# A change to a kernel

A Trainium2 kernel in Tile. Each change is traced through the code before it is run; then its result is given, and at the end why.

## The inputs

From the reference program:

~~~python
D_MODEL = 1024
BATCH = 1
SEQ = 512
DEPTH = 1
CTX_LEN = 256
GRID_W = 64
EPS = 1e-6
POOL_WINDOWS = (2, 4, 8, 16)
POOL_WIDTH = D_MODEL // 2
POOL_GROUP = POOL_WIDTH // len(POOL_WINDOWS)
RET_HEADS = 4
RET_DK = 128
RET_DV = 256
RET_CHUNK = 128
ROPE_BASE = 10000.0
QK_WIDTH = RET_HEADS * RET_DK
V_WIDTH = RET_HEADS * RET_DV
OFF_POOL = 0
OFF_Q = OFF_POOL + POOL_WIDTH
OFF_K = OFF_Q + QK_WIDTH
OFF_V = OFF_K + QK_WIDTH
OFF_G = OFF_V + V_WIDTH
OFF_MERGE = OFF_G + V_WIDTH
IN_WIDTH = OFF_MERGE + 2 * D_MODEL
PEER_HEADS = 8
PEER_NKEYS = 128
PEER_EXPERTS = PEER_NKEYS * PEER_NKEYS
PEER_TOPK = 16
PEER_DQ = 256
PEER_BLOCK = 128
kernel_name = "hybrid_pool_retention_peer_dit"
_drawn_inputs = setup_inputs
def setup_inputs(seed: int = 0) -> dict:
    key = jax.random.key(seed)
    ks = jax.random.split(key, 24)
    f32 = jnp.float32
    D = D_MODEL
    def nrm(k, shape, s):
        return jax.random.normal(k, shape, f32) * s
    base_logit = jnp.log(2.0 ** (5.0 + jnp.arange(RET_HEADS, dtype=f32)) - 1.0)
    return {
        'x': nrm(ks[0], (BATCH, SEQ, D), 1.0),
        'c': nrm(ks[1], (BATCH, D), 1.0),
        'ctx': nrm(ks[2], (BATCH, CTX_LEN, D), 1.0),
        'c_ctx': nrm(ks[3], (D,), 1.0),
        'ada_w': nrm(ks[4], (DEPTH, D, 6 * D), 0.5 * D ** -0.5),
        'ada_b': nrm(ks[5], (DEPTH, 6 * D), 0.02),
        'norm_mix_g': 1.0 + nrm(ks[6], (DEPTH, D), 0.02),
        'norm_ffn_g': 1.0 + nrm(ks[7], (DEPTH, D), 0.02),
        'w_in': nrm(ks[8], (DEPTH, D, IN_WIDTH), D ** -0.5),
        'pool_w': nrm(ks[9], (DEPTH, len(POOL_WINDOWS), POOL_GROUP, POOL_GROUP), POOL_GROUP ** -0.5),
        'pool_scale': 1.0 + nrm(ks[10], (DEPTH, POOL_WIDTH), 0.1),
        'pool_out': nrm(ks[11], (DEPTH, POOL_WIDTH, D), POOL_WIDTH ** -0.5),
        'ret_decay': base_logit[None, None, :] + nrm(ks[12], (DEPTH, 2, RET_HEADS), 0.1),
        'ret_norm_g': 1.0 + nrm(ks[13], (DEPTH, V_WIDTH), 0.02),
        'ret_out': nrm(ks[14], (DEPTH, V_WIDTH, D), V_WIDTH ** -0.5),
        'w_out': nrm(ks[15], (DEPTH, D, D), D ** -0.5),
        'peer_wq': nrm(ks[16], (DEPTH, D, PEER_HEADS * PEER_DQ), D ** -0.5),
        'peer_keys': nrm(ks[17], (DEPTH, PEER_HEADS, 2, PEER_NKEYS, PEER_DQ // 2), (PEER_DQ // 2) ** -0.5),
        'peer_u': nrm(ks[18], (DEPTH, PEER_EXPERTS, D), D ** -0.5),
        'peer_v': nrm(ks[19], (DEPTH, PEER_EXPERTS, D), 0.5),
        'final_g': 1.0 + nrm(ks[20], (D,), 0.02),
    }
def setup_inputs(seed=0):
    import zlib
    import numpy as np
    out = dict(_drawn_inputs(seed))
    spreads = {}
    factors = {'norm_mix_g': 6.316,
     'norm_ffn_g': 35.544,
     'pool_scale': 2.943,
     'ret_norm_g': 23.492,
     'final_g': 8.745}
    for name, (base, spread) in spreads.items():
        noise = np.random.default_rng([zlib.crc32(name.encode()), seed]).standard_normal(out[name].shape)
        drawn = base * np.exp(spread * noise) if base else spread * noise
        out[name] = __import__('jax').numpy.asarray(drawn.astype(out[name].dtype))
    for name, factor in factors.items():
        out[name] = (out[name] * factor).astype(out[name].dtype)
    return out
~~~

## The kernel

This version passes the check below. Parts that the changes do not touch are left out, as marked.

~~~python
from contextlib import ExitStack
from itertools import islice
import numpy as np
import concourse.bacc as bacc
import concourse.bass as bass
import concourse.tile as tile
from concourse import bass_utils, mybir
F32 = mybir.dt.float32
F32R = mybir.dt.float32r
I32 = mybir.dt.int32
U32 = mybir.dt.uint32
AF = mybir.ActivationFunctionType
ALU = mybir.AluOpType
AX = mybir.AxisListType
F16 = mybir.dt.float16
PSUM = bass.MemoryType.PSUM
P = 128
D = 1024
KC = D // P
T = 512
TB = T // P
C = 256
EPS = 1e-6
WINDOWS = (2, 4, 8, 16)
HEADS = 4
DV = 256
PH = 8
TOPK = 16
NB = 3
NUV = 6
MG = 8
NG = 2
GSCALE = 32768.0
NRAW = 3
NH = 2
AHEAD = 31
JE = 121
LATE = 118
LAST = 4
GATHER = 10
LAG = 2
CREDIT = 1.2
NT = 16
NI = 4
QU = 4
CAND = [(0, 1, 16), (1, 1, 8), (2, 2, 5), (4, 4, 3), (8, 8, 1)]
NCAND = sum(n * w for _, n, w in CAND)
NC = -(-NCAND // NI) * NI
K_REL = 0
K_RELC = K_REL + 896
K_COS = K_RELC + 640
K_SIN = K_COS + 512
K_CNT = K_SIN + 512
K_IOTA = K_CNT + 4 * 512
K_ID = K_IOTA + 128
K_END = K_ID + 128
def shape_constants():
    k = np.zeros((P, K_END), np.float32)
    p = np.arange(P, dtype=np.float32)[:, None]
    k[:, K_REL:K_REL + 896] = np.arange(896, dtype=np.float32)[None] - 384 - p
    k[:, K_RELC:K_RELC + 640] = np.arange(640, dtype=np.float32)[None] - 128 - p
    quarter = 32
    inv = (np.float32(10000.0) ** (-np.arange(quarter, dtype=np.float32) / np.float32(quarter))).astype(np.float32)
    row = np.repeat(np.arange(8, dtype=np.float32), 64)
    col = np.tile(np.arange(64, dtype=np.float32), 8)
    ang = np.concatenate([row[:, None] * inv, col[:, None] * inv], axis=-1).T
    cos, sin = np.cos(ang), np.sin(ang)
    k[:, K_COS:K_COS + 512] = np.concatenate([cos, cos], 0)
    k[:, K_SIN:K_SIN + 512] = np.concatenate([sin, -sin], 0)
    t = np.arange(T)
    for g, w in enumerate(WINDOWS):
        lo = np.clip(t - w // 2, 0, T)
        hi = np.clip(t + w - w // 2, 0, T)
        k[:, K_CNT + g * 512:K_CNT + (g + 1) * 512] = (1.0 / (hi - lo)).astype(np.float32)[None]
    k[:, K_IOTA:K_IOTA + 128] = np.arange(128, dtype=np.float32)[None]
    k[:, K_ID:K_ID + 128] = np.eye(P, dtype=np.float32)
    return k
def layout(x, c, ctx, c_ctx, ada_w, ada_b, norm_mix_g, norm_ffn_g, w_in, pool_w, pool_scale, pool_out,
           ret_decay, ret_norm_g, ret_out, w_out, peer_wq, peer_keys, peer_u, peer_v, final_g):
    def col(a):
        return np.asarray(a).reshape(-1, P).T
    def groups(w):
        w = np.asarray(w)
        kc = w.shape[0] // P
        return np.ascontiguousarray(w.reshape(kc, P, -1, 256).transpose(2, 1, 0, 3))
    a = {}
    a["x"] = np.ascontiguousarray(np.asarray(x)[0])
    a["ctx"] = np.ascontiguousarray(np.asarray(ctx)[0])
    aw = np.asarray(ada_w)[0]
    a["ada0"] = np.ascontiguousarray(aw[:, 1024:2048].reshape(2, 4, P, 4, 256).transpose(3, 0, 2, 1, 4)).reshape(8, P, D)
    a["ada1"] = np.concatenate([aw[:, :1024].T, aw[:, 2048:].T]).reshape(40, P, D)
    a["crow"] = np.concatenate([np.asarray(c).reshape(1, D), np.asarray(c_ctx).reshape(1, D)], axis=1)
    a["cols"] = np.ascontiguousarray(np.concatenate([
        np.stack([col(np.asarray(c)[0]), col(c_ctx)], -1).reshape(P, 16),
        col(np.asarray(ada_b)[0]), col(np.asarray(norm_mix_g)[0]), col(np.asarray(norm_ffn_g)[0]),
        col(np.asarray(pool_scale)[0]), col(np.asarray(ret_norm_g)[0])], 1).astype(np.float32))
    a["decay"] = np.ascontiguousarray(np.asarray(ret_decay)[0].reshape(1, 8))
    a["fg"] = np.ascontiguousarray(np.asarray(final_g).reshape(1, D))
    a["w_in"] = groups(np.asarray(w_in)[0])
    a["pool_w"] = np.ascontiguousarray(np.asarray(pool_w)[0].transpose(1, 0, 2))
    a["pool_out"] = groups(np.asarray(pool_out)[0])
    a["ret_out"] = groups(np.asarray(ret_out)[0])
    a["w_out"] = groups(np.asarray(w_out)[0])
    a["wq"] = groups(np.asarray(peer_wq)[0])
    a["keys"] = np.ascontiguousarray(np.asarray(peer_keys)[0].reshape(16, P, P).transpose(2, 0, 1))
    a["uv"] = np.concatenate([np.asarray(peer_u)[0], np.asarray(peer_v)[0]], axis=1)
    u = np.asarray(peer_u)[0].reshape(P, P, KC, P).transpose(1, 3, 2, 0).reshape(P, P, D)
    v = np.asarray(peer_v)[0].reshape(P, P, D).transpose(1, 0, 2)
    a["uvd"] = np.concatenate([u, v], axis=2)
    a["kc"] = shape_constants()
    return a
C_C = 0
C_ADAB = 16
C_NMG = C_ADAB + 48
C_NFG = C_NMG + 8
C_PS = C_NFG + 8
C_RNG = C_PS + 4
C_END = C_RNG + 8
class Build:
    def __init__(self, tc, I, O):
        self.tc, self.nc, self.I, self.O = tc, tc.nc, I, O
    def split(self, src, hi, lo, eng_hi=None, eng_lo=None):
        nc = self.nc
        if eng_hi is nc.vector or eng_hi is nc.gpsimd:
            eng_hi.tensor_copy(hi, src)
        else:
            nc.scalar.copy(hi, src)
        (eng_lo or nc.vector).tensor_tensor(lo, src, hi.bitcast(F32), ALU.subtract)
    def mm3(self, out, a, b, first, last):
        mm = self.nc.tensor.matmul
        mm(out, a[0], b[0], start=first, stop=False)
        mm(out, a[0], b[1], start=False, stop=False)
        mm(out, a[1], b[0], start=False, stop=last)
    def load(self, src):
        raw = self.wp.tile([P, D], F32, name="raw", tag="raw", bufs=NRAW)
        self.nc.sync.dma_start(raw.rearrange("p (k n) -> p k n", n=src.shape[2]) if len(src.shape) == 3 else raw, src)
        return raw
    def split_hi(self, raw):
        hi = self.wp.tile([P, D], F32R, name="hi", tag="hi", bufs=4)
        self.nc.scalar.copy(hi, raw)
        return hi
    def split_lo(self, raw, hi, eng):
        lo = self.wp.tile([P, D], F32R, name="lo", tag="lo", bufs=4)
        eng.tensor_tensor(lo, raw, hi.bitcast(F32), ALU.subtract)
        return hi, lo
    def split_w(self, raw, eng):
        return self.split_lo(raw, self.split_hi(raw), eng)
    def columns(self, parts):
        return [[t[:, k * 256:(k + 1) * 256] for t in x for k in range(4)] for x in zip(*parts)]
    def wgroup(self, src, kc=KC, lo=None):
        return self.columns([self.split_w(self.load(src[:, k:k + 4]), lo or self.nc.vector)
                             for k in range(0, kc, 4)])
    def ps(self, tag=""):
        tag = "ps" + tag if "ps" + tag in self.ptags else "ps"
        return self.pp.tile([P, 512], F32, name="ps", tag=tag, bufs=self.ptags[tag])
    def rstd(self, out, ss, scale):
        nc = self.nc
        nc.vector.tensor_scalar(out, ss, scale, EPS, ALU.mult, ALU.add)
        nc.scalar.activation(out, out, AF.Sqrt)
        nc.vector.reciprocal(out, out)
    def row_bcast(self, out, col):
        nc = self.nc
        for h in range(2):
            ps = self.ps()
            for j in range(4):
                nc.tensor.matmul(ps[:, j * P:(j + 1) * P], col[:, h * 4 + j:h * 4 + j + 1].to_broadcast([P, P]),
                                 self.ident, start=True, stop=True)
            nc.scalar.copy(out[:, h * 512:(h + 1) * 512], ps)
    def build(self):
        nc, tc, I = self.nc, self.tc, self.I
        with ExitStack() as es:
            self.es = es
            dr = es.enter_context(tc.tile_pool(name="dram", bufs=1, space=bass.MemoryType.DRAM))
            self.xd = dr.tile([T, D], F32, name="xd")
            self.md = dr.tile([4, D], F32, name="md")
            self.gd = dr.tile([P, NB * P // NT, P, NT], F32, name="gd")
            self.pes = es.enter_context(ExitStack())
            self.pp = self.pes.enter_context(tc.tile_pool(name="pp", bufs=1, space=PSUM))
            self.ptags = {"ps": 6, "psU": 2}
            self.cp = cp = es.enter_context(tc.tile_pool(name="const", bufs=1))
            self.ident = cp.tile([P, P], F32, name="ident")
            nc.sync.dma_start(self.ident, I["kc"][:, K_ID:K_ID + P])
            self.modc = cp.tile([P, 32], F32, name="modc")
            self.wp = es.enter_context(tc.tile_pool(name="w", bufs=1))
            self.xs = es.enter_context(ExitStack())
            self.front()
            self.mr = es.enter_context(tc.tile_pool(name="rows", bufs=1))
            self.peer()
    def front(self):
        nc, tc, I = self.nc, self.tc, self.I
        with ExitStack() as es:
            hp = es.enter_context(tc.tile_pool(name="hT", bufs=1))
            self.cols = hp.tile([P, C_END], F32, name="cols")
            nc.sync.dma_start(self.cols, I["cols"])
            self.decays(hp)
            hx = [hp.tile([P, KC, T], F32R, name=f"hx{i}") for i in range(2)]
            ys = es.enter_context(ExitStack())
            yp = ys.enter_context(tc.tile_pool(name="y", bufs=1, side="right"))
            self.y = [yp.tile([P, 2, D], F32, name=f"yy{i}") for i in range(2)]
            with tc.tile_pool(name="hc", bufs=1, side="right") as p:
                hcx = [p.tile([P, KC, C], F32R, name=f"hc{i}") for i in range(2)]
                kq = self.mods(hx, hcx)
                with tc.tile_pool(name="attn", bufs=1) as ap:
                    self.attention(ap, hx, hcx, kq)
            with tc.tile_pool(name="post", bufs=1) as op:
                self.post(op, hx, ys)
    def decays(self, hp):
        nc, I = self.nc, self.I
        dc = hp.tile([P, 8], F32, name="dc")
        nc.sync.dma_start(dc, I["decay"].to_broadcast([P, 8]))
        e = hp.tile([P, 8], F32, name="lg_e")
        z = hp.tile([P, 8], F32, name="lg_z")
        z2 = hp.tile([P, 8], F32, name="lg_z2")
        lg = hp.tile([P, 8], F32, name="lg")
# ... lines 215 to 228 left out
        nlb = hp.tile([P, 4], F32, name="nlb")
        nc.vector.tensor_scalar(nlb, lg[:, 4:8], -1.0, None, ALU.mult)
        lc = hp.tile([P, 8], F32, name="lc")
# ... lines 232 to 234 left out
    def mods(self, hx, hcx):
        nc, tc, I = self.nc, self.tc, self.I
        cols = self.cols
        with tc.tile_pool(name="mods", bufs=1) as mp:
            sc = mp.tile([P, KC, 2], F32, name="sc")
            nc.scalar.activation(sc.rearrange("p a b -> p (a b)"), cols[:, C_C:C_C + 16], AF.Silu)
            crow = mp.tile([P, 2 * D], F32, name="crow")
            for v in range(2):
                self.row_bcast(crow[:, v * D:(v + 1) * D], sc[:, :, v])
            ss = mp.tile([P, 6], F32, name="ss")
            rs = mp.tile([P, 6], F32, name="rs")
            m1 = mp.tile([P, 2, KC, 2], F32, name="m1")
            xT = mp.tile([P, KC, 6 * P], F32, name="xT")
            xs = []
            for b in range(6):
                xb = mp.tile([P, D], F32, name=f"xb{b}")
# ... lines 251 to 253 left out
            for b in range(6):
                junk = mp.tile([P, D], F32, name="junka", tag="junka", bufs=1)
# ... lines 256 to 264 left out
            def ada(r, i):
                a = mp.tile([P, D], F32, name=f"ada{r}", tag=f"ada{r}", bufs=3)
                nc.sync.dma_start(a, I[f"ada{r}"][i] if r else I["ada0"][i])
                return a
            def shift_scale(i):
                pm = self.ps("U")
                for k in (2 * i, 2 * i + 1):
# ... lines 272 to 276 left out
                    for v in range(2):
                        junk = mp.tile([P, D], F32, name="junk", tag="junk", bufs=1)
# ... lines 279 to 283 left out
                mrow = mp.tile([2, 256], F32, name="mrow", tag="mrow", bufs=2)
# ... lines 285 to 290 left out
                for r in range(2):
                    nc.vector.tensor_tensor(m1[:, r, ks], m1[:, r, ks], cols[:, C_ADAB + 8 * r + 2 * i:C_ADAB + 8 * r + 2 * i + 2]
                                            .unsqueeze(2).to_broadcast([P, 2, 2]), ALU.add)
                nc.vector.scalar_tensor_tensor(m1[:, 1, ks], m1[:, 1, ks], 1.0,
                                               cols[:, C_NMG + 2 * i:C_NMG + 2 * i + 2].unsqueeze(2).to_broadcast([P, 2, 2]),
                                               ALU.add, ALU.mult)
            def modulate(i):
                for k in (2 * i, 2 * i + 1):
                    for src, h, v in ((0, hcx, 1), (2, hx, 0)):
                        n = h[0].shape[2]
                        t = xT[:, k, src * P:src * P + n]
                        m, c = m1[:, 1, k, v:v + 1], m1[:, 0, k, v:v + 1]
                        if v:
                            nc.scalar.activation(t, t, AF.Identity, scale=m, bias=c)
                        else:
                            nc.vector.tensor_scalar(t, t, m, c, ALU.mult, ALU.add)
                        self.split(t, h[0][:, k], h[1][:, k])
            def transpose(ks):
                for k in ks:
                    for b0, n in ((0, 2), (2, 4)):
                        pt = self.ps()
                        for b in range(n):
                            nc.tensor.transpose(pt[:, b * P:(b + 1) * P], xs[b0 + b][:, k * P:(k + 1) * P], self.ident)
                        nc.scalar.copy(xT[:, k, b0 * P:(b0 + n) * P], pt[:, :n * P])
            kc = [self.ps() for j in range(2)]
            ps = {g: [self.ps() for j in range(2)] for g in gs}
            def project(i):
                for k in (2 * i, 2 * i + 1):
                    first, last = k == 0, k == KC - 1
                    for g in gs:
                        for j in range(2):
                            a = [x[:, k % 4 * 256 + j * P:k % 4 * 256 + (j + 1) * P] for x in w[g][i // 2]]
                            if g == 4:
                                self.mm3(kc[j][:, :C], a, [x[:, k] for x in hcx], first, last)
                            self.mm3(ps[g][j], a, [x[:, k] for x in hx], first, last)
# ... lines 326 to 334 left out
    def late_mods(self, mp):
        nc, I, cols = self.nc, self.I, self.cols
        crow = mp.tile([P, D], F32, name="crow2")
        nc.sync.dma_start(crow, I["crow"][:, 0:D].to_broadcast([P, D]))
        nc.scalar.activation(crow, crow, AF.Silu)
        for j in range(32):
            a = mp.tile([P, D], F32, name="ada2", tag="ada2", bufs=2)
# ... lines 342 to 348 left out
    def mod_row(self, out, v):
        self.nc.sync.dma_start(out, self.md[v:v + 1].to_broadcast([P, D]))
    def project_T(self, g, h, n, emit):
        w = self.wgroup(self.I["w_in"][g], lo=self.nc.gpsimd if g < 10 else None)
        for j in range(2):
            for hh, nn, tag in zip(h, n, range(len(n))):
                ps = self.ps()
                for k in range(KC):
                    self.mm3(ps[:, :nn], [a[k][:, j * P:(j + 1) * P] for a in w], [a[:, k] for a in hh],
                             k == 0, k == KC - 1)
                emit(2 * g + j, tag, ps[:, :nn])
    def project(self, g, hs, emit):
        w = self.wgroup(self.I["w_in"][g], lo=self.nc.gpsimd if g < 10 else None)
        b = 0
        for h in hs:
            for i in range(h[0].shape[2] // P):
                ps = self.ps()
                for k in range(KC):
                    self.mm3(ps[:, :256], [a[:, k, i * P:(i + 1) * P] for a in h], [a[k] for a in w],
                             k == 0, k == KC - 1)
                emit(b, ps[:, :256])
                b += 1
    def attention(self, ap, hx, hcx, kq):
        nc, tc, I = self.nc, self.tc, self.I
        KS = float(np.float32(128.0) ** np.float32(-0.5))
        rope = ap.tile([P, 2, T], F32, name="rope")
        nc.sync.dma_start(rope, I["kc"][:, K_COS:K_COS + 1024].rearrange("p (a b) -> p a b", a=2))
        rel = ap.tile([P, 896 + 640], F32, name="rel")
        nc.sync.dma_start(rel, I["kc"][:, K_REL:K_REL + 1536])
        lg, nlb, lc = self.lg
        def pair(shape, name, bufs=1):
            return [ap.tile([P] + shape, F32R, name=name + str(i), tag=name + str(i), bufs=bufs) for i in range(2)]
        def roped(ps, to):
            t = [ap.tile([P, T], F32, name=f"rp{i}", tag=f"rp{i}", bufs=2 - i) for i in range(2)]
            nc.vector.tensor_tensor(t[0], ps, rope[:, 0], ALU.mult)
            nc.vector.tensor_tensor(t[1][0:64], ps[64:128], rope[64:128, 1], ALU.mult)
            nc.vector.tensor_tensor(t[1][64:128], ps[0:64], rope[0:64, 1], ALU.mult)
            nc.vector.tensor_tensor(t[0], t[0], t[1], ALU.add)
            self.split(t[0], to[0], to[1])
        ks, qs, vs, scs = {}, {}, {}, {}
        def k_emit(f, tag, ps):
            h = f - 8
            if tag == 0:
                ks[h] = pair([C + T], "k", 2)
                self.split(ps, ks[h][0][:, :C], ks[h][1][:, :C])
            else:
                roped(ps, [x[:, C:] for x in ks[h]])
        def q_emit(f, tag, ps):
            qs[f - 4] = pair([T], "q", 2)
            roped(ps, qs[f - 4])
        def values(h):
            vs[h] = pair([6, DV], "v", 2)
            self.project(6 + h, [hcx, hx], lambda b, ps: self.split(ps, vs[h][0][:, b], vs[h][1][:, b]))
        def scores(h):
            tab = ap.tile([P, 896], F32, name="tab", tag="tab", bufs=1)
            t1 = ap.tile([P, 896], F32, name="tabt", tag="tabt", bufs=1)
# ... lines 405 to 407 left out
            tabc = ap.tile([P, 640], F32, name="tabc", tag="tabc", bufs=1)
            nc.scalar.activation(tabc, rel[:, 896:], AF.Exp, scale=lg[:, h:h + 1], bias=lc[:, h:h + 1])
            nc.scalar.activation(t1[:, :640], rel[:, 896:], AF.Exp, scale=nlb[:, h:h + 1], bias=lc[:, 4 + h:5 + h])
            nc.vector.tensor_tensor(tabc, tabc, t1[:, :640], ALU.add)
            k, q = ks.pop(h), qs.pop(h)
            scs[h] = []
            for m in range(6):
                ps = self.ps()
                self.mm3(ps, [x[:, m * P:(m + 1) * P] for x in k], q, True, True)
                s = ap.tile([P, T], F32, name="sc", tag="sc", bufs=2)
# ... lines 418 to 421 left out
        def retain(h):
            sc, v = scs.pop(h), vs.pop(h)
            for b in range(TB):
                ps = self.ps()
                for m in range(6):
                    self.mm3(ps[:, :DV], [x[:, b * P:(b + 1) * P] for x in sc[m]], [x[:, m] for x in v],
                             m == 0, m == 5)
                nc.scalar.copy(self.y[b // 2][:, b % 2, h * DV:(h + 1) * DV], ps[:, :DV])
# ... lines 430 to 447 left out
    def post(self, op, hx, ys):
        nc, tc, I = self.nc, self.tc, self.I
        cols = self.cols
        pm = [op.tile([P, 4, T], F32R, name=f"pm{i}", tag=f"pm{i}") for i in range(2)]
        yT = [op.tile([P, KC, T], F32R, name=f"yT{i}") for i in range(2)]
        pd = op.tile([P, 4, T], F32, name="pd")
        pw = op.tile([P, 4, P], F32, name="pw")
        nc.sync.dma_start(pw, I["pool_w"])
        with tc.tile_pool(name="pool", bufs=1) as p:
# ... lines 457 to 459 left out
        self.mp = self.xs.enter_context(tc.tile_pool(name="mg", bufs=1, side="right"))
        self.mg = [self.mp.tile([P, KC, T], F32R, name=f"mg{i}") for i in range(2)]
        with tc.tile_pool(name="late", bufs=1) as p:
            self.merge(op, hx, pm, yT, self.mg, self.late_mods(p))
    def pooling(self, op, hx, pd):
        nc, tc, I = self.nc, self.tc, self.I
        cols = self.cols
        def p_emit(g, tag, ps):
            w = WINDOWS[g]
            cnt = op.tile([P, T], F32, name="cnt", tag="cnt", bufs=1)
            nc.sync.dma_start(cnt, I["kc"][:, K_CNT + g * T:K_CNT + (g + 1) * T])
            a = op.tile([P, T + 16], F32, name="pa", tag="pa", bufs=2)
# ... lines 472 to 476 left out
            while s < w:
                n -= s
                nxt = op.tile([P, T + 16], F32, name="pb", tag=f"pb{s % 3}", bufs=1)
# ... lines 480 to 487 left out
    def gate(self, op, hx, yT, pd, pw, pm):
        nc, tc, I = self.nc, self.tc, self.I
        cols = self.cols
        st = op.tile([P, TB, HEADS, 6], F32, name="st")
        mv = op.tile([P, TB, HEADS, 2], F32, name="mv")
        rs = op.tile([P, TB, HEADS], F32, name="rsy")
# ... lines 494 to 498 left out
        def g_emit(h):
            def go(b, ps):
                sg = op.tile([P, DV], F32, name="sg", tag="sg", bufs=2)
                nc.scalar.activation(sg, ps, AF.Silu)
                y = self.y[b // 2][:, b % 2, h * DV:(h + 1) * DV]
                nc.vector.tensor_scalar(y, y, mv[:, b, h, 0:1], rs[:, b, h:h + 1], ALU.subtract, ALU.mult)
                nc.vector.tensor_tensor(y, y, sg, ALU.mult)
            return go
# ... lines 507 to 515 left out
        for k in range(KC):
# ... lines 517 to 519 left out
            t = op.tile([P, T], F32, name="yTt", tag="yTt", bufs=2)
            nc.scalar.mul(t, pt, cols[:, C_RNG + k:C_RNG + k + 1])
            self.split(t, yT[0][:, k], yT[1][:, k])
    def merge(self, op, hx, pm, yT, mg, late):
        nc, tc, I = self.nc, self.tc, self.I
        def some(n=3):
            for _ in islice(late, n):
                pass
        for g in range(4):
            gate = {}
            def m_emit(which):
                def go(f, tag, ps):
                    t = op.tile([P, T], F32, name="gt", tag="gt", bufs=4)
                    nc.scalar.activation(t, ps, AF.Sigmoid)
                    gate[which, f % 2] = t
                return go
# ... lines 536 to 556 left out
        for _ in late:
            pass
    def output(self, p):
        nc, tc, I, cols = self.nc, self.tc, self.I, self.modc
        hT = self.hT
        xr = self.xs.enter_context(tc.tile_pool(name="xr", bufs=1, side="right")).tile([P, TB, D], F32, name="xr")
        g1 = p.tile([P, D], F32, name="g1")
        a2 = p.tile([P, D], F32, name="a2")
        s2 = p.tile([P, D], F32, name="s2")
        ps = self.ps()
        nc.tensor.transpose(ps[0:32, 0:P], self.modc, self.ident)
        rows = p.tile([32, P], F32, name="mrows")
# ... lines 569 to 573 left out
        ss = p.tile([P, 2, TB], F32, name="ss2")
        rs = p.tile([P, TB], F32, name="rs2")
        def project(g, b, w):
# ... lines 577 to 580 left out
            t = p.tile([P, 256], F32, name="ot", tag="ot", bufs=2)
# ... lines 582 to 584 left out
            if g % 2:
                junk = p.tile([P, 512], F32, name="junk2", tag="junk2", bufs=1)
# ... lines 587 to 593 left out
        def normed(b):
            diag = p.tile([P, P], F32, name="diag", tag="diag", bufs=2)
            nc.vector.tensor_scalar(diag, self.ident, rs[:, b:b + 1], None, ALU.mult)
            for h in range(2):
                ps = self.ps()
                t = p.tile([P, 4, P], F32, name="ht", tag="ht", bufs=2)
                for i in range(4):
# ... lines 601 to 603 left out
                    if i % 2:
                        nc.scalar.activation(t[:, i], ps[:, i * P:(i + 1) * P], AF.Identity, scale=m, bias=c)
                    else:
                        nc.vector.tensor_scalar(t[:, i], ps[:, i * P:(i + 1) * P], m, c, ALU.mult, ALU.add)
# ... lines 608 to 623 left out
    def peer(self):
        nc, tc, I = self.nc, self.tc, self.I
        mr = self.mr
        self.hf = mr.tile([P, D], F32, name="hf")
        self.eidx = mr.tile([P, PH * TOPK], I32, name="eidx")
        self.gw0 = mr.tile([P, 1, PH * TOPK], F32, name="gw0")
        self.hT = [mr.tile([P, KC, NB * P], F32R, name=f"hfT{i}") for i in range(2)]
        self.ioh = mr.tile([P, P], F16, name="ioh")
        self.g0 = self.pool("g0")
        self.early = ExitStack()
        self.queries()
    def pool(self, name, **kw):
        return self.es.enter_context(self.tc.tile_pool(name=name, bufs=1, **kw))
    def queries(self):
        nc, tc, I = self.nc, self.tc, self.I
        hT = self.hT
        with tc.tile_pool(name="out", bufs=1) as p:
            self.output(p)
        self.rt_es = ExitStack()
        self.rt = self.rt_es.enter_context(tc.tile_pool(name="routes", bufs=1))
        es = ExitStack()
        hp = es.enter_context(tc.tile_pool(name="h0", bufs=1))
        h0 = [hp.tile([P, KC, P], F32R, name=f"h0T{i}") for i in range(2)]
        self.xs.close()
        self.ring = self.pool("ring", side="right")
        tp = self.early.enter_context(tc.tile_pool(name="topk0", bufs=1, side="right"))
        kp = es.enter_context(tc.tile_pool(name="keys", bufs=1))
        self.gw = kp.tile([P, NB, PH * TOPK], F32, name="gw")
        self.ef = kp.tile([P, NB, PH * TOPK], F32, name="ef")
        self.keys = kp.tile([P, 16, P], F32, name="keys")
        nc.sync.dma_start(self.keys, I["keys"])
        iota = kp.tile([P, P], F32, name="iota")
        nc.sync.dma_start(iota, I["kc"][:, K_IOTA:K_IOTA + P])
        nc.gpsimd.tensor_copy(self.ioh, iota)
        s0 = tp.tile([P, PH, 1, 2, P], F32, name="s0")
        self.acts, self.us, self.uraw = [], {}, {}
        self.ul = self.split_to = QU
        with tc.manual_schedule():
# ... lines 662 to 664 left out
            self.z0 = tp.tile([P, PH], F32, name="z0")
            self.experts()
    def heads(self, kp, s0, h0):
        nc, tc, I = self.nc, self.tc, self.I
        N = NB * P
        hT, keys = self.hT, self.keys
        raws, ws, steps = {}, {}, {}
        def load(h):
            if h < PH:
                raws[h] = [self.load(I["wq"][h][:, k:k + 4]) for k in (0, 4)]
        def split_hi(h):
            if h < PH:
                ws[h] = [self.split_hi(x) for x in raws[h]]
        def split_lo(h, eng):
            if h < PH:
                ws[h] = self.columns([self.split_lo(x, y, eng) for x, y in zip(raws[h], ws[h])])
        def first():
            for i in range(2):
                ps = self.ps()
                for k in range(4):
                    nc.tensor.transpose(ps[:, k * P:(k + 1) * P], self.hf[:, (4 * i + k) * P:(4 * i + k + 1) * P],
                                        self.ident)
                d = [a[:, 4 * i:4 * i + 4] for a in h0]
                self.split(ps.rearrange("p (k n) -> p k n", k=4), d[0], d[1])
        def query(h, j):
            ps = self.ps()
            for k in range(KC):
                self.mm3(ps[:, :N], [a[k][:, j * P:(j + 1) * P] for a in ws[h]], [a[:, k] for a in hT],
                         k == 0, k == KC - 1)
            q = kp.tile([P, N], F32, name="qq", tag="qq", bufs=2)
            nc.scalar.copy(q, ps[:, :N])
            return q
        def scores(h, j, q, s):
            ps = self.ps()
            for b in range(NB):
                nc.tensor.matmul(ps[:, b * P:(b + 1) * P], q[:, b * P:(b + 1) * P], keys[:, 2 * h + j],
                                 start=True, stop=True)
            nc.scalar.copy(s[:, :, j], ps[:, :N].rearrange("p (b n) -> p b n", b=NB))
        def u_load(n):
            if n < QU:
                self.uraw[n] = kp.tile([P, D], F32, name="ur", tag="ur", bufs=1)
                nc.sync.dma_start(self.uraw[n], I["uvd"][n, :, :D])
        def u_split(n):
            raw = self.uraw.pop(n)
            u2 = self.g0.tile([P, 3, D], F32R, name="u2", tag="G", bufs=1)
            hi, lo = u2[:, 0], u2[:, 1]
            nc.scalar.copy(hi, raw)
            nc.vector.tensor_tensor(lo, raw, hi.bitcast(F32), ALU.subtract)
            self.us[n] = hi, lo
# ... lines 714 to 718 left out
        for h in range(PH):
# ... lines 720 to 750 left out
            s = kp.tile([P, NB, 2, P], F32, name="s", tag="s", bufs=2)
# ... lines 752 to 758 left out
            q0 = kp.tile([P, 256], F32, name="q0", tag="q0", bufs=1)
# ... lines 760 to 764 left out
            q0 = kp.tile([P, 256], F32, name="q0T", tag="q0T", bufs=1)
# ... lines 766 to 778 left out
        for _ in steps.pop(PH - 2):
# ... lines 780 to 787 left out
        z = kp.tile([P, NB * PH], F32, name="z")
        self.softmax(self.gw, z, False)
        for _ in last:
            pass
        self.routes(kp)
    def ask(self, to):
        for n in range(self.ul, min(to, AHEAD)):
            self.uraw[n] = self.load_u(n)
            self.ul = n + 1
    def prep(self, n, eng):
        if self.split_to <= n < AHEAD:
            self.ask(n + 3)
            self.us[n] = self.split_w(self.uraw.pop(n), eng)
            self.split_to = n + 1
    def ups(self):
        for j in range(AHEAD):
            if j > QU + 2:
                self.prep(j + 1, self.nc.vector)
            for a in self.up_steps(j, self.us.pop(j)):
                if a is not None:
                    self.acts.append(a)
                yield
    def run_up(self, halves):
        for _ in islice(self.ahead, halves):
            pass
    def topk(self, tp, h, s, blocks, bufs, eng=None):
        nc = self.nc
        NEG = -3.0e38
        n = len(blocks)
        b0 = blocks[0]
        tag = f"{n}"
        def new(shape, dt, name):
            return tp.tile([P, n] + shape, dt, name=name + tag, tag=name + tag, bufs=bufs)
        def best(of):
            for lo in (0, 8):
                for v, i, a in of:
                    nc.vector.max(out=v[:, lo:lo + 8], in_=a)
                for v, i, a in of:
                    nc.vector.max_index(i[:, lo:lo + 8], v[:, lo:lo + 8], a)
                if lo == 0:
                    for v, i, a in of:
                        nc.vector.match_replace(a, v[:, 0:8], a, NEG)
        sv, si = new([2, 16], F32, "sv"), new([2, 16], U32, "si")
        best([(sv[:, b, f], si[:, b, f], s[:, b, f]) for b in range(n) for f in range(2)])
        sf = new([2, 16], F32, "sf")
        if b0:
            nc.scalar.mul(sf[:, :, 0], si[:, :, 0], 128.0)
            nc.scalar.copy(sf[:, :, 1], si[:, :, 1])
        else:
            nc.gpsimd.tensor_scalar(sf[:, :, 0], si[:, :, 0], 128.0, None, ALU.mult)
            nc.gpsimd.tensor_copy(sf[:, :, 1], si[:, :, 1])
        yield
        cs, ci = new([NCAND], F32, "cs"), new([NCAND], F32, "ci")
        for src, dst in ((sv, cs), (sf, ci)):
            o = 0
            for a0, m, w in CAND:
                A = src[:, :, 0, a0:a0 + m].unsqueeze(3).to_broadcast([P, n, m, w])
                B = src[:, :, 1, 0:w].unsqueeze(2).to_broadcast([P, n, m, w])
                nc.gpsimd.tensor_tensor(dst[:, :, o:o + m * w].rearrange("p h (a b) -> p h a b", a=m), A, B, ALU.add)
                o += m * w
            if b0:
                yield
        if not b0:
            yield
        bv, bi = new([16], F32, "bv"), new([16], U32, "bi")
        best([(bv[:, b], bi[:, b], cs[:, b]) for b in range(n)])
        pos = new([16, NI], F16, "pos")
        nc.vector.tensor_copy(pos, bi.unsqueeze(3).to_broadcast([P, n, 16, NI]))
        oh = tp.tile([P, n * 16, NC], F16, name="oh", tag="oh", bufs=1)
        sh = [P, n * 16, NC // NI, NI]
        nc.vector.tensor_tensor(oh.rearrange("p k (m i) -> p k m i", i=NI),
                                self.ioh[:, 0:NC].rearrange("p (m i) -> p m i", i=NI).unsqueeze(1).to_broadcast(sh),
                                pos.rearrange("p n k i -> p (n k) i").unsqueeze(2).to_broadcast(sh), ALU.is_equal)
        sl = slice(h * TOPK, (h + 1) * TOPK)
        nc.vector.tensor_tensor((self.gw if b0 else self.gw0)[:, :, sl], bv, bv[:, :, 0:1].to_broadcast([P, n, 16]), ALU.subtract)
        yield
        oe = tp.tile([P, n, 16, NCAND], F32, name="oe", tag="oe", bufs=1) if not b0 else \
            self.rt.tile([P, 2 * NB * P * NI], F32, name="oe", tag="ig", bufs=1)[:, :n * 16 * NCAND].rearrange(
                "p (n k c) -> p n k c", n=n, k=16)
        (nc.gpsimd if eng is None else eng).tensor_tensor(
            oe, oh.rearrange("p (n k) c -> p n k c", n=n)[:, :, :, :NCAND],
            ci.unsqueeze(2).to_broadcast([P, n, 16, NCAND]), ALU.mult)
        yield
        e = self.ef[:, :, sl] if b0 else new([16], F32, "e")
        nc.vector.tensor_reduce(e, oe, axis=AX.X, op=ALU.add)
        if not b0:
            nc.vector.tensor_copy(self.eidx[:, sl], e[:, 0])
    def softmax(self, g, z, exp=True):
        nc = self.nc
        if exp:
            nc.scalar.activation(g, g, AF.Exp)
        g = g.rearrange("p b (h k) -> p (b h) k", k=TOPK)
        nc.vector.tensor_reduce(z, g, axis=AX.X, op=ALU.add)
        nc.vector.reciprocal(z, z)
        nc.vector.tensor_tensor(g, g, z.unsqueeze(2).to_broadcast(list(g.shape)), ALU.mult)
    def fetch(self, s):
        t = self.gp.tile([P, 2 * D], F32, name="uv", tag="uv", bufs=NUV)
        self.nc.gpsimd.indirect_dma_start(
            out=t, out_offset=None, in_=self.I["uv"],
            in_offset=bass.IndirectOffsetOnAxis(ap=self.eidx[:, s:s + 1], axis=0))
        return t
    def dot(self, s, t):
        nc, gp = self.nc, self.gp
        act = gp.tile([P, 2], F32, name="act", tag="act", bufs=3)
        nc.vector.scalar_tensor_tensor(t[:, :D], t[:, :D], 1.0, self.hf, ALU.mult, ALU.mult,
                                       accum_out=act[:, 0:1])
        nc.scalar.activation(act[:, 1:2], act[:, 0:1], AF.Gelu)
        nc.scalar.mul(act[:, 1:2], act[:, 1:2], self.gw0[:, 0, s:s + 1])
        return act
    def combine(self, s, t, act):
        nc = self.nc
        if s == 0:
            nc.vector.tensor_scalar(self.acc, t[:, D:], act[:, 1:2], None, ALU.mult)
        else:
            nc.vector.scalar_tensor_tensor(self.acc, t[:, D:], act[:, 1:2], self.acc, ALU.mult, ALU.add)
    def finish(self, b, o, parts, x, g2, fg):
        nc, gp = self.nc, self.dp
        ss = gp.tile([P, 4], F32, name="ss3", tag="ss3", bufs=3)
        S = [slice(0, 512), slice(512, D)]
        for i, (s, src) in enumerate(zip(S, parts)):
            nc.vector.tensor_tensor(o[:, s], src, g2[:, s], ALU.mult)
            nc.vector.tensor_tensor(o[:, s], o[:, s], x[:, s], ALU.add)
            nc.scalar.activation(x[:, s], o[:, s], AF.Square, accum_out=ss[:, i:i + 1])
        yield
        nc.vector.tensor_tensor(ss[:, 2:3], ss[:, 0:1], ss[:, 1:2], ALU.add)
        self.rstd(ss[:, 3:4], ss[:, 2:3], 1.0 / D)
        yield
        for s in S:
            nc.vector.scalar_tensor_tensor(o[:, s], o[:, s], ss[:, 3:4], fg[:, s], ALU.mult, ALU.mult)
            nc.sync.dma_start(self.O["out"][b * P:(b + 1) * P, s], o[:, s])
    def routes(self, rp):
        nc, dp = self.nc, self.rt
        N = NB * P
        ig = dp.tile([P, 4, N, NI], F16, name="ig", tag="ig", bufs=1)
        self.i12, self.gq = ig[:, 0:2], ig[:, 2:4]
        rep = [P, N, NI]
        ei = rp.tile([P, N], I32, name="ei", tag="qq", bufs=2)
        et = rp.tile([P, N], I32, name="et", tag="qq", bufs=2)
        ij = rp.tile([P, 2, N], F32, name="ij", tag="s", bufs=2)
        gT = rp.tile([P, 2, N], F32, name="gT", tag="s", bufs=2)[:, 0]
        def turned(src):
            pt = self.ps()
            for b in range(NB):
                nc.tensor.transpose(pt[:, b * P:(b + 1) * P], src[:, b], self.ident)
            return pt[:, :N]
        nc.scalar.mul(gT, turned(self.gw), GSCALE)
        gT = gT.unsqueeze(2).to_broadcast(rep)
        nc.scalar.copy(self.gq[:, 0], gT)
        nc.vector.tensor_copy(ei, self.ef.rearrange("p b k -> p (b k)"))
        nc.vector.tensor_scalar(et, ei, 7, None, ALU.logical_shift_right)
        nc.vector.tensor_scalar(ei, ei, 127, None, ALU.bitwise_and)
        nc.vector.tensor_copy(ij[:, 1], ei)
        nc.vector.tensor_copy(ij[:, 0], et)
        self.run_up(2)
        ij = ij.rearrange("p q (b k) -> p q b k", b=NB)
        i2 = turned(ij[:, 1])
        i1 = turned(ij[:, 0])
        nc.scalar.copy(self.i12[:, 0], i1.unsqueeze(2).to_broadcast(rep))
        nc.vector.tensor_tensor(self.gq[:, 1], gT, self.gq[:, 0], ALU.subtract)
        nc.vector.tensor_copy(self.i12[:, 1], i2.unsqueeze(2).to_broadcast(rep))
    def onehots(self, t0, hp):
        nc = self.nc
        ts = slice(t0, t0 + NT)
        o1 = hp.tile([P, NT, P], F16, name="o1", tag="o1", bufs=NH)
        eq = hp.tile([P, NT, P], F16, name="eq", tag="eq", bufs=1)
        o2 = hp.tile([P, 2, NT, P], F16, name="o2", tag="o2", bufs=NH)
        sh = [P, NT, P // NI, NI]
        def wide(o):
            return o.rearrange("p t (m i) -> p t m i", i=NI)
        def tokens(a):
            return a[:, ts].unsqueeze(2).to_broadcast(sh)
        row = self.ioh.rearrange("p (m i) -> p m i", i=NI).unsqueeze(1).to_broadcast(sh)
        nc.vector.tensor_tensor(wide(eq), row, tokens(self.i12[:, 1]), ALU.is_equal)
        nc.vector.tensor_tensor(wide(o1), row, tokens(self.i12[:, 0]), ALU.is_equal)
        for r in range(2):
            nc.vector.tensor_tensor(wide(o2[:, r]), wide(eq), tokens(self.gq[:, r]), ALU.mult)
        return o1, o2
    def weights(self, t0, o, hp):
        nc = self.nc
        o1, o2 = o
        st = hp.tile([P, P, NT], F32, name="st", tag="st", bufs=2)
        for t in range(0, NT, 4):
            ps = self.ps().rearrange("p (t m) -> p t m", m=P)
            for i in range(4):
                for r in range(2):
                    nc.tensor.matmul(ps[:, i], o1[:, t + i], o2[:, r, t + i], start=r == 0, stop=r == 1)
            nc.scalar.mul(st[:, :, t:t + 4], ps.rearrange("p t m -> p m t"), 1.0 / GSCALE)
        nc.scalar.dma_start(self.gd[:, t0 // NT], st)
    def load_u(self, j):
        return self.load(self.I["uvd"][j, :, :D])
    def up(self, j, u):
        for a in self.up_steps(j, u):
            pass
        return a
    def up_steps(self, j, u):
        nc, mr = self.nc, self.mr
        N = NB * P
        ps = self.ps("U")
        for k in range(KC):
            self.mm3(ps[:, :N], [a[:, k * P:(k + 1) * P] for a in u], [a[:, k] for a in self.hT], k == 0, k == KC - 1)
            if k == KC // 2 - 1:
                yield
        a = self.ring.tile([P, N], F32, name="a", tag="a", bufs=AHEAD + 1)
        nc.scalar.activation(a, ps[:, :N], AF.Gelu)
        yield a
    def experts(self):
        nc, tc, I = self.nc, self.tc, self.I
        N = NB * P
        es = ExitStack()
        Gs = {}
        def place(p):
            Gs[p] = (dp if p % 2 else self.g0).tile([P, N // NT, MG, NT], F32, name="G", tag="G", bufs=1)
        def read(p, b0=0, b1=N // NT):
            nc.sync.dma_start(Gs[p][:, b0:b1], self.gd[:, b0:b1, p * MG:(p + 1) * MG])
        def load_v(j):
            return self.load(I["uvd"][j, :, D:])
        def run_v(to, eng):
            while nv[0] < to:
                for n in range(nv[1], min(nv[0] + 2, P)):
                    vs[n] = load_v(n)
                    nv[1] += 1
                vs[nv[0]] = self.split_w(vs[nv[0]], eng)
                nv[0] += 1
        acts = {}
        nt = [0]
        def run_times(to):
            while nt[0] < min(to, P):
                j = nt[0]
                a = acts[j].rearrange("p (b t) -> p b t", t=NT)
                nc.vector.tensor_tensor(a, a, Gs[j // MG][:, :, j % MG], ALU.mult)
                nt[0] += 1
        def weigh(j, eng):
            run_times(j + 1)
            a = acts.pop(j)
            if j < P - LAST - 2:
                ph, pl = [dp.tile([P, N], F32R, name=x, tag=x, bufs=2) for x in ("ph", "pl")]
            else:
                ph, pl = [self.ring.tile([P, N], F32R, name=x, tag="a", bufs=AHEAD + 1) for x in ("ph", "pl")]
            self.split(a, ph, pl, None, eng)
            return ph, pl
        def down(j, b, p, v, halves=(0, 1)):
            pb = [x[:, b * P:(b + 1) * P] for x in p]
            for h in halves:
                s = slice(h * 512, (h + 1) * 512)
                self.mm3(Y[b][h], pb, [x[:, s] for x in v], j == 0, j == P - 1)
        live, heads = [], iter(self.topk0)
        def tick(new=True):
            if new:
                live.extend(islice(heads, 1))
            live[:] = [x for x in live if next(x, True) is None]
        us, vs, ps = {}, {}, {}
        nv = [0, 0]
        with tc.tile_pool(name="hot", bufs=1) as hp:
            todo = list(range(0, N, NT))
            place(0)
            oh = self.onehots(0, hp)
            for i, t0 in enumerate(todo):
                self.run_up(1 if i % 3 or i == 3 else 2 if i else 4)
                if i >= len(todo) - 2:
                    self.prep(self.split_to, nc.vector)
                now = oh
                if i + 1 < len(todo):
                    oh = self.onehots(todo[i + 1], hp)
                self.weights(t0, now, hp)
                if i in (13, 20):
                    read(0, *{13: (0, 10), 20: (10, 18)}[i])
        self.rt_es.close()
        self.ask(AHEAD)
        vs[0] = load_v(0)
        read(0, 18, 22)
        read(0, 22)
        vs[1] = load_v(1)
        nv[1] = 2
        self.dp = dp = self.pool("dense")
        place(1)
        tick()
        tick()
        self.run_up(3)
        self.prep(self.split_to, nc.vector)
        tick()
        self.run_up(2)
        run_v(1, nc.gpsimd)
        self.prep(self.split_to, nc.vector)
        tick()
        acts.update(enumerate(self.acts))
        run_times(3)
        ps[0] = weigh(0, nc.vector)
        self.run_up(2 * AHEAD)
        acts.update(enumerate(self.acts[1:], 1))
        tick()
        self.pes.close()
        self.pp = es.enter_context(tc.tile_pool(name="pd", bufs=1, space=PSUM))
        self.ptags = {"ps": 2}
        Y = [[self.pp.tile([P, 512], F32, name=f"Y{b}{h}", bufs=1) for h in range(2)] for b in range(NB)]
        S = PH * TOPK
        slots, fetched, done, credit = {}, 0, 0, 0.0
        asked = [0] * LAG
        nu = ns = nl = AHEAD
        def goal(j):
            return min(P, AHEAD + (j + 1) * (P - AHEAD) // JE)
        for j in range(P):
            if j == GATHER:
                self.early.close()
                self.gp = es.enter_context(tc.tile_pool(name="gather", bufs=1, side="right"))
                self.acc = self.gp.tile([P, D], F32, name="acc", bufs=1)
            deep = j >= JE
            for n in (j + 1, j + 2, j + 3) if j > P - LAST - 4 else (j + 1,):
                if n < P and n not in ps and n >= j:
                    ps[n] = weigh(n, nc.vector)
            run_v(min(P, j + 4 if deep else j + 2), nc.vector)
            while nl < goal(j + 2):
                us[nl] = self.load_u(nl)
                nl += 1
            p, k = divmod(j - MG + 3, MG)
            if j < 2:
                read(1, 12 * j, 12 * j + 12)
            if p >= 0 and p + 2 < P // MG and k < 6:
                if k == 0:
                    place(p + 2)
                read(p + 2, 4 * k, 4 * k + 4)
            hi = {}
            for n in range(ns, goal(j + 1)):
                hi[n] = self.split_hi(us[n])
            if j < P - LAST:
                for b in range(NB):
                    down(j, b, ps[j], vs[j])
                del ps[j], vs[j]
            ready = list(range(done, asked[0]))
            cr = [self.dot(s, slots[s]) for s in ready]
            run_times(j + 4)
            for n in hi:
                us[n] = self.split_lo(us[n], hi[n], nc.vector)
                ns += 1
            for s, act in zip(ready, cr):
                self.combine(s, slots.pop(s), act)
            done = asked[0]
            while nu < goal(j):
                acts[nu] = self.up(nu, us.pop(nu))
                nu += 1
            if j % 10 in (0, 1, 3, 4, 6, 7, 9):
                tick()
            if j == GATHER - 1:
                self.softmax(self.gw0, self.z0)
            if j >= GATHER:
                credit += CREDIT
                while credit >= 1 and fetched < S:
                    slots[fetched] = self.fetch(fetched)
                    fetched += 1
                    credit -= 1
            asked = asked[1:] + [fetched]
            if j == LATE:
                assert fetched == S
                fin = [self.gp.tile([P, 2 * D], F32, name="uv", tag="uv", bufs=NUV) for _ in range(3)]
                fin = [x[:, i * D:(i + 1) * D] for x in fin for i in range(2)]
                self.mod_row(fin[0], 3)
                nc.sync.dma_start(fin[1], I["fg"].to_broadcast([P, D]))
            if LATE < j <= LATE + 4:
                b = j - LATE - 1
                nc.sync.dma_start(fin[2 + b], self.xd[b * P:(b + 1) * P])
        for b in range(NB):
            for h in range(2):
                for j in range(P - LAST, P):
                    down(j, b, ps[j], vs[j], [h])
        assert not live and fetched == S
        last = [self.finish(0, self.acc, [self.acc[:, 0:512], self.acc[:, 512:]], fin[2], fin[0], fin[1])] + [self.finish(1 + b, self.wp.tile([P, D], F32, name="od", tag="raw", bufs=NRAW), Y[b],
                                   fin[3 + b], fin[0], fin[1]) for b in range(NB)]
# ... lines 1154 to 1156 left out
def kernel(**inputs):
    a = layout(**inputs)
    nc = bacc.Bacc("TRN2", target_bir_lowering=False, num_devices=1)
    I = {k: nc.dram_tensor(k, v.shape, mybir.dt.from_np(v.dtype), kind="ExternalInput").ap() for k, v in a.items()}
    out = nc.dram_tensor("out", (T, D), F32, kind="ExternalOutput").ap()
    with tile.TileContext(nc) as tc:
        Build(tc, I, {"out": out}).build()
    if not nc.is_finalized():
        nc.finalize()
    res = bass_utils.run_bass_kernel_spmd(nc, [a], core_ids=[0])
    return res.results[0]["out"].reshape(1, T, D)
~~~

## The check

Each version is built for the chip and then run in the instruction-level simulator with its race detector on. The run must end, and the outputs must be finite and agree with the reference within bounds. A version can fail by a data race, a semaphore race, a deadlock, NaN or inf, wrong values, a read of memory that it has not written, or a refusal by the build. The simulator fills memory that was never written with NaN and refuses most reads of bytes that still belong to an earlier tile. Tile gives a tile its slot at its first write; tiles of one tag take their slots in the order in which the code first writes them, while other ready work may be reordered; a deadlock over slots is found when the kernel is built. The race detector takes semaphore waits and drains, with what follows from them, as order. Queue order serves between TensorE's matmuls and transposes, except in the row-tile case below; on another engine it does not order a compute instruction's write after an earlier compute instruction's read, whatever the distance. It also counts as data races, when nothing orders them, two engines on one PSUM bank and 32-partition quadrant, reads included; two matmuls from different row tiles of one tiling mode into one bank and quadrant; and two Pool instructions in which different Q7 cores both read or both write the same 16 partitions, the cores being counted from each operand's start partition. A wait on an engine's compute instruction covers its earlier compute instructions. Most reads of SBUF or PSUM bytes last written under another tensor's name are refused, padding included.

## Change 1, to the kernel above

~~~diff
--- before.py
+++ after.py
@@ -40,6 +40,7 @@
 GATHER = 10
 LAG = 2
 CREDIT = 1.2
+NA = 8
 NT = 16
 NI = 4
 QU = 4
@@ -924,7 +925,7 @@
         ei = rp.tile([P, N], I32, name="ei", tag="qq", bufs=2)
         et = rp.tile([P, N], I32, name="et", tag="qq", bufs=2)
         ij = rp.tile([P, 2, N], F32, name="ij", tag="s", bufs=2)
-        gT = rp.tile([P, 2, N], F32, name="gT", tag="s", bufs=2)[:, 0]
+        self.gT = gT = self.ring.tile([P, N], F32, name="gT", tag="a", bufs=AHEAD + 1)
         def turned(src):
             pt = self.ps()
             for b in range(NB):
@@ -949,7 +950,7 @@
         nc = self.nc
         ts = slice(t0, t0 + NT)
         o1 = hp.tile([P, NT, P], F16, name="o1", tag="o1", bufs=NH)
-        eq = hp.tile([P, NT, P], F16, name="eq", tag="eq", bufs=1)
+        eq = hp.tile([P, NT, P], F16, name="eq", tag="eq", bufs=NH)
         o2 = hp.tile([P, 2, NT, P], F16, name="o2", tag="o2", bufs=NH)
         sh = [P, NT, P // NI, NI]
         def wide(o):
@@ -959,12 +960,17 @@
         row = self.ioh.rearrange("p (m i) -> p m i", i=NI).unsqueeze(1).to_broadcast(sh)
         nc.vector.tensor_tensor(wide(eq), row, tokens(self.i12[:, 1]), ALU.is_equal)
         nc.vector.tensor_tensor(wide(o1), row, tokens(self.i12[:, 0]), ALU.is_equal)
-        for r in range(2):
-            nc.vector.tensor_tensor(wide(o2[:, r]), wide(eq), tokens(self.gq[:, r]), ALU.mult)
-        return o1, o2
+        part = [P, NT - NA, P // NI, NI]
+        nc.vector.tensor_tensor(wide(o2[:, 0, :NT - NA]), wide(eq[:, :NT - NA]),
+                                self.gq[:, 0, t0:t0 + NT - NA].unsqueeze(2).to_broadcast(part), ALU.mult)
+        nc.vector.tensor_tensor(wide(o2[:, 1]), wide(eq), tokens(self.gq[:, 1]), ALU.mult)
+        return o1, o2, eq
+    def weighted(self, t0, o):
+        for t in range(NT - NA, NT):
+            self.nc.scalar.activation(o[1][:, 0, t], o[2][:, t], AF.Copy, scale=self.gT[:, t0 + t:t0 + t + 1])
     def weights(self, t0, o, hp):
         nc = self.nc
-        o1, o2 = o
+        o1, o2, _ = o
         st = hp.tile([P, P, NT], F32, name="st", tag="st", bufs=2)
         for t in range(0, NT, 4):
             ps = self.ps().rearrange("p (t m) -> p t m", m=P)
@@ -1041,6 +1047,7 @@
             todo = list(range(0, N, NT))
             place(0)
             oh = self.onehots(0, hp)
+            self.weighted(0, oh)
             for i, t0 in enumerate(todo):
                 self.run_up(1 if i % 3 or i == 3 else 2 if i else 4)
                 if i >= len(todo) - 2:
@@ -1049,6 +1056,8 @@
                 if i + 1 < len(todo):
                     oh = self.onehots(todo[i + 1], hp)
                 self.weights(t0, now, hp)
+                if i + 1 < len(todo):
+                    self.weighted(todo[i + 1], oh)
                 if i in (13, 20):
                     read(0, *{13: (0, 10), 20: (10, 18)}[i])
         self.rt_es.close()
~~~

### Trace

**Step 1. The hunks.**
- `NA = 8` is a new constant, so `NT - NA` is 8.
- `gT` moves from pool `rp` (tag "s", `[P, 2, N]`) to `self.ring` (tag "a", `[P, N]` F32, 32 slots) and is kept as `self.gT`.
- `eq` goes from `bufs=1` to `bufs=NH`, which is 2, in pool "hot".
- `onehots`: plane 0 of `o2` is written by VectorE for tokens 0..7 only; plane 1 is written for all 16; `eq` is returned too.
- `weighted` is new: eight ScalarE `AF.Copy` activations per group, reading `eq` and `self.gT` and writing `o2[:, 0, t]` for t = 8..15.
- `weights` unpacks three values. `experts` calls `weighted(0, oh)` before the loop, and `weighted(todo[i + 1], oh)` after each `weights` except the last.

**Step 2. Are the new names and shapes right?**
`self.gT = gT = ...` binds the tile. The later `gT = gT.unsqueeze(2).to_broadcast(rep)` rebinds only the local name, so `self.gT` stays `[P, 384]`. It is written whole by `nc.scalar.mul(gT, turned(self.gw), GSCALE)`, under its own name, before any read. The slice `self.gT[:, t0 + t:t0 + t + 1]` reaches column 383 at t0 = 368, t = 15, inside the tile.

`self.gq[:, 0, t0:t0 + 8]` is `[P, 8, 4]`; unsqueezed and broadcast it is `[P, 8, 32, 4]`, equal to `part`. These shapes agree.

**Step 3. Is the value of the upper half the same?**
Before, plane 0 held `eq * gq[:, 0]`, where `gq[:, 0]` is the F16 rounding of `gT` by `nc.scalar.copy`. Now it holds the F16 rounding of `eq * gT` with `eq` 0 or 1. The Trainium skill's ScalarE page gives `func(scale * in + bias)` in fp32 and allows a per-partition scale; partitions here are the expert slots of one token, which is what the scale must vary over. The residual `gq[:, 1]` is unchanged, so the two planes still add up to `gT`. Softmax weights times 32768 stay below the F16 maximum. Numerically this closes.

**Step 4. Is `o2` complete before TensorE reads it?**
First trip: `onehots(0)` writes plane 0 tokens 0..7 and plane 1, `weighted(0, oh)` writes tokens 8..15, then `weights(0, now)` reads. Middle trip i = 12: `onehots(208)`, `weights(192)`, `weighted(208)`; the next trip reads 208. Last trip i = 23: nothing new is made, and group 368 was completed at the end of i = 22. All 16 tokens are written each time, and Tile orders the matmul after both writers.

**Step 5. Can the slots lock or race?**
`eq(i+1)` takes the slot of `eq(i-1)`, whose last reader `weighted` was issued at the end of trip i-2. `o2(i+1)` takes that of `o2(i-1)`, read by `weights` in trip i-1. ScalarE's copies for i+1 stand behind the `nc.scalar.mul(st...)` of trip i, which waits for matmuls later than every read of `o2(i-1)`. VectorE's `onehots(i+1)` waits on nothing ScalarE does later. No cycle appears.

**Step 6. Does the ring hold one more tile?**
Tag "a" has 32 slots. The ahead phase makes 31 `a` tiles, and `gT` is the 32nd, so none must be released early. `gT`'s last read is in `weighted(368)`, before `up(31)` needs a slot. The ring's size is unchanged at 32 × 1536 = 49152 bytes. This closes too.

**Step 7. Does the extra `eq` buffer fit?**
It adds 16 × 128 × 2 = 4096 bytes per partition to "hot". The pools open with it, in bytes per partition:
- const: 512 + 128 = 640.
- w: 11 × 4096 = 45056.
- rows: hf 4096, eidx 512, gw0 512, hfT 24576, ioh 256 = 29952.
- g0: 12288.
- routes, closed only by `self.rt_es.close()` after the hot block: 4 × 384 × 4 × 2 = 12288.
- ring: 49152.
- topk0, open until `self.early.close()` at j = 10: s0 8192, z0 32, and the working tiles.
- hot after the change: o1 8192, eq 8192, o2 16384, st 16384 = 49152.

Working tiles of `topk` for n = 1, with NCAND = 54 and NC = 56: `oh` 1792, `oe` 3456, and per buffer sv, si, sf 128 each, cs and ci 224 each after padding, bv, bi and e 64 each, pos 128: 1152.

Without the per-buffer part: 640 + 45056 + 29952 + 12288 + 12288 + 49152 = 149376; plus 8192 + 32 + 1792 + 3456 = 162848; plus 49152 = 212000. With one buffer the sum is 213152.

**Step 8. How many buffers, and against what limit?**
The call that passes `bufs` is in left-out lines. The ticks bound it: each `tick()` adds a head and advances the live ones, oldest first. `ci` is written in a head's second step and read by the `oe` product in its fourth, while the next head writes its own `ci` one tick after the first. One buffer would put that write ahead of the read that frees the slot, so at least two are needed. The sum is then at least 214304.

The Trainium skill's SBUF page gives 224 KiB active less 16 KiB of descriptor scratch, about 208 KiB, that is 212992. Before the change the same sum with two buffers is 210208, which fits; the change exceeds 212992 by 1312.

**Step 9. Is the count consistent with another peak?**
In the gather phase: 640 + 45056 + 29952 + 12288 + 49152 = 137088; dense 12288 + 6144 + 96 = 18528; gather 49152 + 96 + 4096 = 53344. The total is 208960, below 212992, so the passing code agrees with the limit and already lies near it. What the change removes from tag "s" belonged to the keys pool and frees nothing in "hot". Uncertain remain the unseen `bufs`, the pool handed to block 0's `topk`, and whether "topk0" holds its whole region while its working tiles are unwritten.

**Step 10. Weighing.**
Data flow, values, slots and operands close. The one fault found is space: the second `eq` slot makes the hot phase about 1.3 KB per partition too large, with routes, ring and topk0 all open. It would be met at build, before anything runs. The forecast is a refusal for lack of SBUF. Should it fit after all, the riskiest access would be ScalarE's write of `o2[:, 0, t]`, which the preceding `nc.scalar.mul(st...)` wait on TensorE covers.

Verdict before the run: the build refuses it (chance of passing: 27 in 100).

### Result

The version was refused by the build.

~~~text
ValueError: Not enough space for pool "hot" with 48 kb per partition, max_allocated=0 in MemoryType.SB. There was 46.5625 kb per partition left
  Pool allocated at kernel.py:1046
  line 1172, in kernel: Build(tc, I, {"out": out}).build()
  line 172, in build: with ExitStack() as es:
~~~

## Trying a fix

Steps 7 and 8 found this: the message's 48 kb for "hot" are the 49152 bytes counted there, against 46.5625 kb, 47680 bytes, left. The second `eq` slot, 4096 bytes, causes the 1472-byte overrun. Returning that slot suffices; other tags predate the change.

~~~diff
--- before.py
+++ after.py
@@ -951,5 +951,5 @@
         ts = slice(t0, t0 + NT)
         o1 = hp.tile([P, NT, P], F16, name="o1", tag="o1", bufs=NH)
-        eq = hp.tile([P, NT, P], F16, name="eq", tag="eq", bufs=NH)
+        eq = hp.tile([P, NT, P], F16, name="eq", tag="eq", bufs=1)
         o2 = hp.tile([P, 2, NT, P], F16, name="o2", tag="o2", bufs=NH)
         sh = [P, NT, P // NI, NI]
~~~

"hot" falls to 45056 bytes, 44 kb, below the 46.5625 kb left. The new risk is the single slot: `eq` of the next group must wait for ScalarE's `weighted` of the current one. That call stands before the next `onehots`, so the wait points backwards and closes no cycle. `gT` still makes 32 ring tiles with the 31 `a` tiles. A fault in the `AF.Copy` activations or their rounding, hidden by the refusal, remains possible. Chance of passing: 87 in 100.

The patched version passed the check.

The run confirms that "hot" fits with one `eq` slot and that the outputs computed with the `AF.Copy` products agree within the bounds; the patched version was not run on a chip. The patch cures the fault for the check. It gives up the second `eq` slot, hence the overlap of VectorE's next `eq` with ScalarE's reads in `weighted`. The split at `NA` and `gT` in the ring stay; neither was run alone.

## Why change 1 failed

The rule is the build's: a pool must fit into what the pools still open leave free in each partition. With `bufs=1` on `eq`, "hot" asks for 45056 bytes, which leaves 2624 to spare; that protected it before the change. Moving `gT` neither enlarged the ring, whose `bufs=AHEAD + 1` is unchanged, nor freed anything here, since tag "s" belonged to the keys pool.

On a chip. The build refuses this version, so no program exists and nothing reaches a chip.

The trace in hindsight. Steps 7 and 8 decided it, by adding the pools open around "hot". Their printed sums recount correctly: 49152 for "hot" and 214304 with two buffers. Step 8's "exceeds 212992 by 1312" and step 10's "about 1.3 KB per partition too large" miss the true shortage, 49152 − 47680 = 1472; the remaining 160 bytes are not traced to a printed tile. The two-buffer figure rested on the left-out call that passes `bufs`, and the result is close to it. The result also bears on step 9's doubt: the space left fits a "topk0" that holds its working tiles while "hot" is open. Steps 2 to 4 and 6 hold for the patched version too, which ran. In the patched version `eq(i+1)` waits for `weighted` of group i, at the end of trip i-1.

To carry over. When a change enlarges a pool, by more `bufs` or by new or larger tiles, add up in bytes per partition every pool open at the same time, those opened later included, and look for the close calls that come only afterwards.
